# A change to a kernel

A Trainium2 kernel in raw Bass. Each change is traced through the code before it is run; then its result is given, and at the end why.

## The inputs

From the reference program:

~~~python
D_MODEL = 1024
BATCH = 1
SEQ = 512
DEPTH = 2
SSM_WIDTH = D_MODEL // 2
SSM_GROUP = 16
SSM_GROUPS = SSM_WIDTH // SSM_GROUP
SSM_STATE = 64
POOL_WIDTH = D_MODEL // 2
POOL_WINDOWS = (2, 4, 8, 16)
POOL_GROUP = POOL_WIDTH // len(POOL_WINDOWS)
HEAD_DIM = 64
N_HEADS = (D_MODEL // 2) // HEAD_DIM
N_KV_HEADS = 2
GQA_GROUP = N_HEADS // N_KV_HEADS
ATTN_WIDTH = N_HEADS * HEAD_DIM
KV_WIDTH = N_KV_HEADS * HEAD_DIM
BRANCH_WIDTH = D_MODEL // 2
N_BRANCH = 3
CMP_BLOCK = 32
CMP_STRIDE = 16
CMP_HIDDEN = 256
SEL_BLOCK = 64
SEL_TOP = 16
WINDOW = 512
Q_BLOCK = 64
ROPE_THETA = 10000.0
FF_HIDDEN = -(-8 * D_MODEL // (3 * 256)) * 256
DEEPNORM_ALPHA = (2 * DEPTH) ** 0.25
DEEPNORM_BETA = (8 * DEPTH) ** -0.25
LN_EPS = 1e-5
NEG = -1e30
IN_SIZES = (SSM_WIDTH, POOL_WIDTH, ATTN_WIDTH) + (KV_WIDTH,) * 6 + (3 * N_HEADS, N_BRANCH * D_MODEL)
IN_WIDTH = sum(IN_SIZES)
IN_OFFSETS = tuple(sum(IN_SIZES[:i + 1]) for i in range(len(IN_SIZES) - 1))
~~~

The reference program's inputs, by name, type and shape:

~~~text
x: float32 [1, 512, 1024]
positions: int32 [1, 512]
w_in: float32 [2, 1024, 5400]
ssm_a_re: float32 [2, 32, 64]
ssm_a_im: float32 [2, 32, 64]
ssm_log_dt: float32 [2, 32]
ssm_b_re: float32 [2, 32, 64, 16]
ssm_b_im: float32 [2, 32, 64, 16]
ssm_c_re: float32 [2, 32, 16, 64]
ssm_c_im: float32 [2, 32, 16, 64]
ssm_d: float32 [2, 512]
ssm_w_glu: float32 [2, 512, 1024]
pool_w: float32 [2, 4, 128, 128]
pool_scale: float32 [2, 512]
cmp_pos: float32 [2, 2, 32, 64]
cmp_w1: float32 [2, 2, 2048, 256]
cmp_b1: float32 [2, 2, 256]
cmp_w2: float32 [2, 2, 256, 64]
w_branch: float32 [2, 3, 512, 1024]
w_out: float32 [2, 1024, 1024]
ln_g: float32 [2, 2, 1024]
ln_b: float32 [2, 2, 1024]
ffn_w_in: float32 [2, 1024, 5632]
ffn_w_out: float32 [2, 2816, 1024]
~~~

## The kernel

This version passes the check below. Parts that the changes do not touch are left out, as marked.

~~~python
import math
from contextlib import ExitStack
import numpy as np
import concourse.bass as bass
from concourse import mybir
D, S, L, P = 1024, 512, 2, 128
KD = D // P
FF = 2816
KF = FF // P
HD, CH, NCMP, CSTR = 64, 256, 31, 16
NP = 32
SG, SC, SN = 32, 16, 64
TAP, NCH = 8, S // 8
GP = SG // 2
# ... lines 15 to 17 left out
SCALE = HD ** -0.5
# ... lines 19 to 24 left out
NA1, NA2, NB1, NB2, NGL, NC, NO, NF, NG = 6, 4, 2, 4, 4, 10, KD, 2 * KF, KF
# ... lines 26 to 35 left out
NSLAB = OG + NG
ACT_OUTS = OGL
DGL, DC, DF = 0, 8, 40
DVE_OUTS = DF + NF
# ... lines 40 to 47 stand in the diff
CN = {}
_at = 0
for _n, _w in (("ident", P), ("rot", P), ("dmask", P), ("cadd", 4 * NP), ("c01", 4 * NP), ("icnt", 64), ("inv", 1), ("sum4", 24), ("sgn", 1)):
    CN[_n] = (_at, _at + _w)
    _at += _w
NCN = _at
def build_program(nc, wstream, w1s, smalls, norms, consts, xin, pos, out):
# ... lines 55 to 59 left out
    ADD, SUB, MUL, MAX, MIN = ALU.add, ALU.subtract, ALU.mult, ALU.max, ALU.min
    scr_u = nc.dram_tensor("scratch_u", (4, SC, 8, TAP, NCH), f32).ap()
    scr_x = nc.dram_tensor("scratch_x", (P, 4, D), f32).ap()
    scr_k = nc.dram_tensor("scratch_k", (4, SC, 8, 2 * P), f32).ap()
    base = -(-nc.sbuf_base // 32) * 32
    used = {}
    def place(name, at, shape, dt=f32):
        n = 1
        for d in shape[1:]:
            n *= d
        used[name] = (at, at + n)
        return nc.alloc_sbuf_tensor_at(name, shape, dt, offset=base + 4 * at)
    top = [0]
    def own(name, shape, dt=f32):
        n = 1
        for d in shape[1:]:
            n *= d
        n = -(-n // 8) * 8
        t = place(name, top[0], shape, dt)
        top[0] += n
        return t
    xf_at = top[0]
    top[0] += KD * S
    xh = own("xh", [P, KD, S], f32r)
    xl = own("xl", [P, KD, S], f32r)
    raw = own("raw", [P, 2, 1024])
    whi = own("whi", [P, 2, 1024], f32r)
    wlo = own("wlo", [P, 2, 1024], f32r)
    big_at = top[0]
    top[0] += 2 * KF * S
    hh = place("hh", big_at, [P, KF, S], f32r)
    hl = place("hl", big_at + KF * S, [P, KF, S], f32r)
    gates = place("gates", big_at, [P, 16, S])
    whi_end = place("whi_end", big_at, [P, 3, 1024], f32r)
    wlo_end = place("wlo_end", big_at + 3072, [P, 3, 1024], f32r)
    xt = place("xt", xf_at, [P, 4, D])
    w1 = place("w1", big_at, [P, 2, 16 * CH])
    nsh = place("nsh", big_at + 8192, [P, 4, S], f32r)
    nsl = place("nsl", big_at + 10240, [P, 4, S], f32r)
    plh = place("plh", xf_at, [P, 4, S], f32r)
    pll = place("pll", xf_at + 2048, [P, 4, S], f32r)
    glh = place("glh", big_at + 16384, [P, 4, S], f32r)
    gll = place("gll", big_at + 18432, [P, 4, S], f32r)
    upool = place("upool", big_at + 20480, [P, 4, S])
    ys_at = top[0]
    ysh = own("ysh", [P, 4, S], f32r)
    ysl = own("ysl", [P, 4, S], f32r)
    mgh = place("mgh", ys_at, [P, KD, S], f32r)
    mgl = place("mgl", big_at + 12288, [P, KD, S], f32r)
    cos_t = own("cos_t", [P, S])
    sin_t = own("sin_t", [P, S])
    kv_at = top[0]
# ... lines 112 to 118 stand in the diff
    vct = own("vct", [2 * NP, P])
    gq = own("gq", [P, 4, 24])
    tiny = own("tiny", [P, 64])
# ... lines 122 to 127 stand in the diff
        nonlocal at
        t = place(name, at, shape)
        at += -(-int(np.prod(shape[1:])) // 8) * 8
        return t
    eph = more("eph", [P, 2, GP, NCH])
    r8m = more("r8m", [P, GP, NCH])
    lam = more("lam", [P, 2, 9, GP])
    php = more("php", [P, 2, 9, GP])
# ... lines 136 to 141 stand in the diff
    tb = more("tb", [P, 576])
    gqt = place("gqt", at, [P, S])
    bch = place("bch", at, [P, 2, GP, SC])
    at += S
    assert at <= big_at + 20480, at - big_at
    at = big_at + 4096
    srot = more("srot", [P, 2, 4, NCH])
    gsc = more("gsc", [P, 2, 4, NCH])
    y8 = more("y8", [P, 4, 8, SC])
    assert at <= big_at + 6144
    yfm = place("yfm", big_at + 6144, [P, 4, S])
    at = xf_at
    vmat = more("vmat", [P, 2, 4, TAP * SC])
    vt = more("vt", [P, 2, 4, P])
    wmat = more("wmat", [P, 2, 4, 9 * SC])
    u8 = more("u8", [P, 8, NCH])
    assert at <= xf_at + 4096
    at = big_at + 8192
    toep_b = more("toep_b", [P, 8, P])
    wmat_b = more("wmat_b", [P, 2, 4, 9 * SC])
    u8_b = more("u8_b", [P, 8, NCH])
    assert at <= big_at + 8192 + 6 * S
    vmat_b = place("vmat_b", big_at + 2048, [P, 2, 4, TAP * SC])
    u8_d = place("u8_d", big_at + 8192 + 6 * S, [P, 8, NCH])
    vmats = (vmat, vmat_b)
    toeps, wmats, u8s = (toep, toep_b), (wmat, wmat_b), (u8, u8_b, u8_c, u8_d)
    ksh = place("ksh", used["toep"][0], [P, 2, S])
    ksh_c = place("ksh_c", big_at + 20480, [P, S])
    ygt = place("ygt", used["toep"][0], [P, S])
    kam = place("kam", ys_at, [SC, 8, P])
    skip = place("skip", ys_at + 1024, [SC, SG, SC])
    at = ys_at
    zpm = more("zpm", [P, 2, 2, S // 2])
    z2 = more("z2", [P, 2, 2, S // 2])
    zb = more("zb", [P, 2, 2, S])
    assert at <= ys_at + 4096
    sct = place("sct", ys_at + 2048, [P, 4, 256])
    hid = place("hid", big_at + 20480 + 1024, [P, 4, 2 * NP])
    hgt = place("hgt", big_at + 20480 + 1280, [P, 4, 2 * NP])
    hidt = place("hidt", big_at + 20480 + 1536, [P, CH])
# ... lines 182 to 189 stand in the diff
    qsh_b = more("qsh_b", [P, S])
    qraw_a = place("qraw_a", big_at + 11776, [P, S])
# ... lines 192 to 204 stand in the diff
    plb = place("plb", xf_at + 2048, [P, 4, S])
    gt = place("gt", kv_at, [P, S])
    gv = place("gv", kv_at + 512, [P, S])
    acc = place("acc", kv_at, [P, 2, S])
    tmp = place("tmp", kv_at + 1024, [P, 2, S])
    tg2 = place("tg2", big_at + 20480, [P, 2, S])
# ... lines 211 to 218 left out
    with ctx:
        ps = ctx.enter_context(nc.psum_tensor("ps", [P, 8, S], f32))
        def sem(name):
            return ctx.enter_context(nc.semaphore(name))
        raw_loaded = [sem("raw_loaded_even"), sem("raw_loaded_odd")]
        hi_ready, lo_ready, slab_done = sem("hi_ready"), sem("lo_ready"), sem("slab_done")
        act_out_freed, dve_out_freed = sem("act_out_freed"), sem("dve_out_freed")
        x_in = [sem("x_in_%d" % g) for g in range(4)]
        x_hi, x_ready = sem("x_hi"), sem("x_ready")
        consts_in, small_head_in, small_in = sem("consts_in"), sem("small_head_in"), sem("small_in")
        w1_in = [sem("w1_keys_in"), sem("w1_values_in")]
        rope_arg, rope_done = sem("rope_arg"), sem("rope_done")
        toep_zero = sem("toep_zero")
        qgate_psum, qgate_copied, qgate_tok, qgate_tanh = (sem(n) for n in ("qgate_psum", "qgate_copied", "qgate_tok", "qgate_tanh"))
        k_shifted, krot_done = [sem("k_rope_shifted"), sem("k_cmp_shifted")], sem("krot_done")
        vtok_psum, vtok_ready = sem("vtok_psum"), sem("vtok_ready")
        z_perm, z_ready = sem("z_perm"), sem("z_ready")
        z2_in = [sem("z2_keys_in"), sem("z2_values_in")]
        hid_tok, hid_copied, hid_psum, hid_biased, hid_ready = (
            sem(n) for n in ("hid_tok", "hid_copied", "hid_psum", "hid_biased", "hid_ready"))
        kc_psum, kc_ready = sem("kc_psum"), sem("kc_ready")
        masks_ready = sem("masks_ready")
        gelu_arg, gelu_tanh = sem("gelu_arg"), sem("gelu_tanh")
        dt_ready, angle_ready, sincos_ready = (sem(n) for n in ("dt_ready", "angle_ready", "sincos_ready"))
        lam_ready, eph_ready = (sem(n) for n in ("lam_ready", "eph_ready"))
        u_stored, u8_in = sem("u_stored"), [sem("u8_in_%d" % j) for j in range(4)]
        mats_even_ready, vt_psum, vt_ready, ka_psum, ka_copied, k_stored, k_zeroed = (
            sem(n) for n in ("mats_even_ready", "vt_psum", "vt_ready", "ka_psum", "ka_copied", "k_stored", "k_zeroed"))
        mats_ready = [mats_even_ready, sem("mats_odd_ready")]
        vmat_ready = sem("vmat_ready")
        toep_in = [sem("toep_in_even"), sem("toep_in_odd")]
# ... lines 250 to 255 stand in the diff
            sem(n) for n in ("s_psum", "s_max", "s_exp", "s_ratio", "p_first", "p_second", "s_tpsum", "pt_first", "pt_second", "o_psum", "o_hi", "o_ready"))
        pool_ready, mix_psum, mix_hi_ready, mix_ready = sem("pool_ready"), sem("mix_psum"), sem("mix_hi_ready"), sem("mix_ready")
        glu_tanh, glu_raw, glu_hi, glu_ready = sem("glu_tanh"), sem("glu_raw"), sem("glu_hi"), sem("glu_ready")
        mg_tanh, mg_raw, mg_hi, mg_ready = sem("mg_tanh"), sem("mg_raw"), sem("mg_hi"), sem("mg_ready")
        t_psum, ln_var, ln_sd, ln_scalars, ln_first, ln_second, xt_psum, ln_x = (
            sem(n) for n in ("t_psum", "ln_var", "ln_sd", "ln_scalars", "ln_first", "ln_second", "xt_psum", "ln_x"))
        ff_tanh, ff_raw, ff_hi, ff_ready = sem("ff_tanh"), sem("ff_raw"), sem("ff_hi"), sem("ff_ready")
        x_stored, x_back = sem("x_stored"), sem("x_back")
        out_done = sem("out_done")
# ... lines 265 to 281 left out
        def sbank(i):
            return 4 if i % 2 == 0 else 0
        def turned_at(i, kv):
            n = P * (i % 8 // 2 + 1)
            return (2, n * kv) if n <= S // 2 else (2 + kv, 0)
# ... lines 287 to 290 left out
        def att_bufs(j):
            return qraws[j % 2], qsh_b if j else qsh_a, pc_b if j else pc_a
        def smv(name, *shape):
            a, b = SM[name]
            v = sm[:, a:b]
# ... lines 296 to 301 left out
        def par_c(name, j):
            return smv(name, GP, SC)[:, 4 * j:4 * j + 4, :]
        def over(tab, q, n, j):
            return tab[:, q, 0:n, 4 * j:4 * j + 4].rearrange("p t g -> p g t").unsqueeze(3).to_broadcast([P, 4, n, SC])
# ... lines 306 to 354 left out
        def _(pool):
            def wait(signal, value):
                pool.drain()
                pool.wait_ge(signal, value)
                pool.tensor_tensor(carry[:, 0:1], carry[:, 1:2], carry[:, 1:2], ADD)
            head = 3 * GP
            def load_head(l):
                pool.dma_start(sm[:, 0:head], smalls[l, :, 0:head]).then_inc(small_head_in, 16)
            def load_small(l):
                pool.dma_start(sm[:, head:NSM], smalls[l, :, head:NSM]).then_inc(small_in, 16)
# ... lines 365 to 368 left out
            wait(x_in[3], 16)
            pool.dma_start(cn[:, :], consts).then_inc(consts_in, 16)
            pool.dma_start(kro[:, 0, :].bitcast(i32), pos.partition_broadcast(P)).then_inc(consts_in, 16)
            pool.dma_start(nrm[:, :, :], norms).then_inc(consts_in, 16)
            load_small(0)
            for j in range(4):
                pool.dma_start(scr_k[j, :, :, 0:P], toep[0:SC, :, :]).then_inc(k_zeroed, 16)
            def tt(o, a, b, op):
                return pool.tensor_tensor(o, a, b, op)
            def cmul(orr, oi, ar, ai, br, bi, t1, t2):
                tt(t1, ar, br, MUL)
                tt(t2, ai, bi, MUL)
                pool.drain()
                tt(orr, t1, t2, SUB)
                pool.drain()
                tt(t1, ar, bi, MUL)
                tt(t2, ai, br, MUL)
                pool.drain()
                return tt(oi, t1, t2, ADD)
            for l in range(L):
                if l:
                    wait(mix_ready, l * 4 + 1)
                    load_head(l)
                    load_small(l)
                wait(sincos_ready, l + 1)
# ... lines 394 to 397 left out
                for w in (1, 2, 4):
                    lo, n = slice(1, w + 1), slice(w + 1, 2 * w + 1)
# ... lines 400 to 407 left out
                while 2 * w < NCH:
# ... lines 409 to 411 left out
                    old, new = slice(0, w), slice(w, 2 * w)
                    cmul(eph[:, 0, :, new], eph[:, 1, :, new], eph[:, 0, :, old], eph[:, 1, :, old],
                         bc(st[:, 12, :], 2, w), bc(st[:, 13, :], 2, w), r8m[:, :, 0:w], r8m[:, :, w:2 * w])
                    pool.drain()
# ... lines 416 to 421 stand in the diff
                    q, q_shift, _ = att_bufs(j)
                    for a in range(0, P, HD):
                        h = HD // 2
                        pool.dma_start(q_shift[a:a + h, :], q[a + h:a + HD, :]).then_inc(q_shifted, 16)
                        pool.dma_start(q_shift[a + h:a + HD, :], q[a:a + h, :]).then_inc(q_shifted, 16)
# ... lines 427 to 429 left out
                for t in range(4):
                    wait(slab_done, l * NSLAB + OC + 15 + t + 3)
                    pool.dma_start(xt[:, t, :], (scr_x if l else xin)[:, t, :]).then_inc(x_back, 16)
        @block.tensor
        def _(pe):
            def products(bank, slot, blocks, hi, lo, first=True, last=True):
                for i, (blk, k) in enumerate(blocks):
                    wh = whi[:, slot, blk * P:blk * P + P]
                    wl = wlo[:, slot, blk * P:blk * P + P]
                    pe.matmul(ps[:, bank, :], wh, hi[:, k, :], start=first and i == 0, stop=False)
                    pe.matmul(ps[:, bank, :], wh, lo[:, k, :], start=False, stop=False)
                    m = pe.matmul(ps[:, bank, :], wl, hi[:, k, :], start=False, stop=last and i == len(blocks) - 1)
                return m
            def x_slab(h, c, bank, freed, o):
                pe.wait_ge(lo_ready, h * 2 + (c + 3))
                pe.wait_ge(freed, o)
                products(bank, c % 2, [(k, k) for k in range(KD)], xh, xl).then_inc(slab_done, 1)
            def x_quarter(n, half, g, x_before):
                cols = slice(2 * P * half, 2 * P * half + 2 * P)
                dst = ps[:, 4 + n % 2, cols]
                pe.wait_ge(x_ready, x_before + 4 * half + g + 1)
                for k in (2 * g, 2 * g + 1):
# ... lines 452 to 457 left out
                    m = pe.matmul(dst, wl, xh[:, k, cols], start=False, stop=k == KD - 1)
                return m
            def residual(n, fh):
                if n % 2 == 0 and fh == 0:
                    pe.wait_ge(x_back, (n // 2 + 1) * 64)
                for t in range(4):
                    for m in range(4):
                        pe.matmul(ps[:, tile_bank(fh, t), P * m:P * m + P], xt[:, t, P * (4 * fh + m):P * (4 * fh + m) + P], ident,
# ... lines 466 to 550 left out
            ident = cnv("ident")
            for l in range(L):
# ... lines 553 to 562 left out
                wg = smv("wg", KD, 32)
# ... lines 564 to 583 left out
                pe.wait_ge(krot_done, l * 3 + 3)
# ... lines 585 to 599 left out
                def s5_kernels(b, j):
                    if j:
                        pe.wait_ge(ka_copied, b)
                    pe.wait_ge(mats_ready[j % 2], l * 2 + (j // 2 + 1))
                    for q in range(2):
                        for g in range(4):
                            for par in range(2):
                                rows = slice(64 * par, 64 * par + 64)
# ... lines 608 to 624 left out
                def s5_outputs(b, j):
# ... lines 626 to 641 left out
                    for gp in range(4):
                        for q in range(2):
                            for par in range(2):
                                rows = slice(64 * par, 64 * par + 64)
# ... lines 646 to 665 left out
                for i in range(2):
                    for j in range(2):
                        rows = slice(64 * j, 64 * j + 2 * NP)
                        m = pe.transpose(ps[:, 6 + j, 2 * NP * i:2 * NP * i + 2 * NP], hidt[rows, P * i:P * i + P], ident[rows, rows])
# ... lines 670 to 676 left out
                w2 = smv("w2", 4, HD)
                for h in range(2):
                    for m2 in range(2):
                        pe.matmul(ps[64 * h:64 * h + 64, 6, 0:NCMP], w2[:, m2, :], hgt[:, m2, NP * h:NP * h + NCMP],
                                  start=m2 == 0, stop=m2 == 1)
                for h in range(2):
                    for m2 in range(2):
                        m = pe.matmul(ps[NP * h:NP * h + NCMP, 7, 0:HD], hgt[:, 2 + m2, NP * h:NP * h + NCMP], w2[:, 2 + m2, :],
                                      start=m2 == 0, stop=m2 == 1)
                m.then_inc(kc_psum, 1)
# ... lines 687 to 703 left out
                def compressed_scores(j, bank):
                    q = att_bufs(j)[0]
                    for t in range(4):
                        m = pe.matmul(ps[:, bank, 2 * NP * t:2 * NP * t + 2 * NP], q[:, P * t:P * t + P], kct[:, :], start=True, stop=True)
                    m.then_inc(cs_psum, 1)
                def compressed_turned(j):
                    pc = att_bufs(j)[2]
                    for t in range(4):
                        m = pe.transpose(ps[0:2 * NP, 3, P * t:P * t + P], pc[:, t, :, :].rearrange("p v n -> p (v n)"), ident)
                    m.then_inc(cs_tpsum, 1)
# ... lines 714 to 725 stand in the diff
                def turned(i):
                    t = i % 8 // 2
                    pe.wait_ge(p_first, l * 32 + (i + 1))
                    pe.wait_ge(p_second, l * 32 + (i + 1))
# ... lines 730 to 736 stand in the diff
                    if i % 8 == 0:
                        pe.wait_ge(o_ready, l * 4 + (j + 1))
                    pe.wait_ge(pt_first, l * 32 + (i + 1))
                    if t > 1:
                        pe.wait_ge(pt_second, l * 16 + (4 * j + (i % 8 - 3)))
                    for k in range(t + 1):
                        for kv in range(2):
                            pe.matmul(ps[64 * kv:64 * kv + 64, 7, P * t:P * t + P], vtok[:, br, k, 64 * kv:64 * kv + 64],
                                      probt[:, i % 2, kv, P * k:P * k + P], start=i % 8 == 0 and k == 0, stop=False)
                    if i % 8 == 3:
                        pe.wait_ge(cs_tready, l * 4 + (j + 1))
                    if br and t:
# ... lines 749 to 753 left out
                def part_slab(n, k0, k1):
                    if k0 == 0:
                        pe.wait_ge(lo_ready, l * NSLAB + (n + 3))
                        pe.wait_ge(act_out_freed, ao + (n + 2))
                    m = products(6, n % 2, [(k, k) for k in range(k0, k1)], xh, xl, k0 == 0, k1 == KD)
                    if k1 == KD:
# ... lines 760 to 765 stand in the diff
                pe.wait_ge(act_out_freed, b1_evicted(10))
                pe.wait_ge(x_state_taken, l * 4 + 4)
                scores(1)
                pe.wait_ge(yfm_in, l * 4 + 3)
                part_slab(OB1 + 11, 0, KD)
                def mix(g):
# ... lines 772 to 775 left out
                    pe.matmul(ps[:, mix_bank(g), :], smv("wpool", 4, P)[:, g, :], pla[:, g, :], start=True, stop=True).then_inc(mix_psum, 1)
                for i in range(32):
# ... lines 778 to 781 left out
                    if u == 6 and j < 3:
                        pe.wait_ge(q_ready, l * 4 + (j + 3))
# ... lines 784 to 818 left out
                for c in range(2 * NC):
                    q, pr = c % 5, c // 5
                    first = do + DC + 8 * pr
                    bank = (0, 2, 0, 1, 2)[q]
# ... lines 823 to 834 left out
                    products(bank + 1, c % 2, four_up, hi, lo).then_inc(slab_done, 1)
# ... lines 836 to 846 left out
        def _(act):
            def split_hi(h, c):
                act.wait_ge(raw_loaded[c % 2], (h + (c // 2 + 1)) * 16)
                act.wait_ge(slab_done, h * 2 + (c + 1))
                act.activation(whi[:, c % 2, :], raw[:, c % 2, :], ACT.Copy).then_inc(hi_ready, 1)
            def split_end_hi(c, slot, free):
                act.wait_ge(raw_loaded[c % 2], (c // 2 + 1) * 16)
                act.wait_ge(slab_done, free + 3)
                act.activation(whi_end[:, slot, :], raw[:, c % 2, :], ACT.Copy).then_inc(hi_ready, 1)
            def split_next_hi(c, free):
                act.wait_ge(raw_loaded[c % 2], (c // 2 + 1) * 16)
                act.wait_ge(slab_done, free + 3)
                act.activation(whi[:, c % 2, :], raw[:, c % 2, :], ACT.Copy).then_inc(hi_ready, 1)
# ... lines 860 to 928 left out
            for q in range(4):
                act.wait_ge(x_in[q], 16)
                act.activation(x_blocks(xh, q), x_part(xt, q), ACT.Copy).then_inc(x_hi, 1)
# ... lines 932 to 934 left out
            for l in range(L):
# ... lines 936 to 939 left out
                def a1_out(i):
                    slab_out(hl_ + i // 2, i % 2)
                    act.activation(pa[:, i, :], ps[:, i % 2 if i > 1 else 4 + i, :], ACT.Copy).then_inc(act_out_freed, 1)
# ... lines 943 to 949 left out
                act.activation(st[:, 0, :], smv("ldt"), ACT.Exp).then_inc(dt_ready, 1)
# ... lines 951 to 984 left out
                act.activation(gqt[:, :], ps[:, 7, :], ACT.Copy).then_inc(qgate_copied, 1)
# ... lines 986 to 1017 left out
                def load_toep(b, j):
                    act.wait_ge(k_stored, b * 16 + 16)
                    rows = scr_k[j].rearrange("c g x -> (c g) x")
# ... lines 1021 to 1028 left out
                act.activation(gq[:, :, :].rearrange("p t c -> p (t c)"), ps[:, 7, 0:96], ACT.Tanh, scale=0.5).then_inc(qgate_tanh, 1)
# ... lines 1030 to 1038 left out
                for j in range(2):
                    rows = slice(64 * j, 64 * j + 2 * NP)
# ... lines 1041 to 1051 left out
                def y_back(b, j, bank):
                    act.wait_ge(yt_psum, b + 1)
                    act.activation(yfm[:, j, :].rearrange("p (h t n) -> p h t n", h=2, t=4),
                                   ps[:, bank, :].rearrange("p (t h n) -> p h t n", h=2, t=4), ACT.Copy).then_inc(yfm_in, 1)
                def b1_split(i):
                    split_hi(hl_ + OB1 // 2, i)
                def u_out(i, n, bank):
                    slab_out(hl_, n)
                    act.activation(upool[:, i, :], ps[:, bank, :], ACT.Copy).then_inc(act_out_freed, 1)
                def gate_out(g, n, bank):
                    slab_out(hl_, n)
                    act.activation(gates[:, g, :], ps[:, bank, :], ACT.Tanh, scale=0.5).then_inc(act_out_freed, 1)
                def query_out(j, n, bank):
                    slab_out(hl_, n)
                    act.activation(att_bufs(j)[0][:, :], ps[:, bank, :], ACT.Copy, scale=SCALE).then_inc(act_out_freed, 1)
                def b1_out(i):
                    n, bank = OB1 + i, 6 if i == 11 else b1_bank(i)
                    if i == 9:
                        query_out(0, n, bank)
                    elif i < 8 and i % 2 == 0:
                        u_out(i // 2, n, bank)
                    else:
                        gate_out({8: 6, 10: 4, 11: 5}.get(i, i // 2), n, bank)
                a2_out(3)
                act.wait_ge(hid_psum, l + 1)
                b1 = smv("b1")
                for i in range(4):
                    x = act.activation(hid[:, i, :], ps[:, 6 + i // 2, 2 * NP * (i % 2):2 * NP * (i % 2) + 2 * NP], ACT.Identity, bias=b1[:, i:i + 1])
# ... lines 1080 to 1083 left out
                act.activation(hgt[:, :, :], hgt[:, :, :], ACT.Tanh, scale=GELU_B).then_inc(gelu_tanh, 1)
# ... lines 1085 to 1114 left out
                def compressed_exp(j):
                    act.wait_ge(cs_shift, l * 4 + (j + 1))
                    pc = att_bufs(j)[2]
                    act.activation(pc[:, :, :, :], pc[:, :, :, :], ACT.Exp).then_inc(cs_exp, 1)
                def exps(i):
# ... lines 1120 to 1133 stand in the diff
                    act.activation(nsh[:, j, :], ps[:, 7, :], ACT.Copy).then_inc(o_hi, 1)
                compressed_exp(0)
                exps(0)
                exps(1)
                scale(0)
                b1_out(11)
                def mix_hi(g):
                    act.wait_ge(mix_psum, l * 4 + (g + 1))
                    act.activation(plh[:, g, :], ps[:, mix_bank(g), :], ACT.Copy, scale=smv("psc")[:, g:g + 1]).then_inc(mix_hi_ready, 1)
                for i in range(32):
# ... lines 1144 to 1147 left out
                    if u < 4:
                        act.activation(probt[:, i % 2, :, 0:w], ps[:, 2, 0:2 * w].rearrange("p (v n) -> p v n", v=2), ACT.Copy).then_inc(pt_first, 1)
                    else:
                        act.activation(probt[:, i % 2, 0, 0:w], ps[:, 2, 0:w], ACT.Copy).then_inc(pt_first, 1)
# ... lines 1152 to 1155 left out
                    if i < 31:
                        scale(i + 1)
# ... lines 1158 to 1165 left out
                    if u == 1:
# ... lines 1167 to 1171 left out
                        act.activation(ygt[:, :], ygt[:, :], ACT.Tanh, scale=GELU_B).then_inc(gelu_tanh, 1)
                    if u == 0 and j:
                        compressed_exp(j)
                    if u == 2:
                        act.wait_ge(cs_tpsum, b + 1)
                        act.activation(pct[:, :], ps[0:2 * NP, 3, :], ACT.Copy).then_inc(cs_tready, 1)
                        act.wait_ge(ygelu_ready, b + 1)
                        act.activation(ysh[:, j, :].rearrange("p (n t) -> p n t", t=TAP), ygt[:, :].rearrange("p (t n) -> p n t", n=NCH), ACT.Copy, scale=0.5)\
                           .then_inc(ys_hi, 1)
                    if j < 3 and at and k1 == KD:
# ... lines 1182 to 1188 left out
                with act.Fori(0, NGL // 2) as i:
                    h = hl_ + OGL // 2 + i
                    for c in range(2):
                        split_hi(h, c + 1)
                        slab_out(h, c)
                        act.activation(gt[:, :], ps[:, 2 * c + 1, :], ACT.Tanh, scale=0.5).then_inc(glu_tanh, 1)
                        act.wait_ge(glu_raw, l * 4 + i * 2 + (c + 1))
                        act.activation(glh[:, ds(i * 2 + c, 1), :].rearrange("p a n -> p (a n)"), gv[:, :], ACT.Copy, scale=0.5).then_inc(glu_hi, 1)
                def merged_hi(pr):
                    act.wait_ge(mg_raw, l * 4 + pr + 1)
                    act.activation(mgh[:, 2 * pr:2 * pr + 2, :], acc[:, :, :], ACT.Copy, scale=0.5 / ALPHA).then_inc(mg_hi, 1)
# ... lines 1200 to 1213 left out
                def ff_pairs(h, i, first):
                    for c in range(4):
                        if not first or c == 3:
                            split_hi(h, c + 1)
                        if c % 2 == 0:
                            slab_out(h, c)
                            act.activation(ft[:, c // 2, :], ps[:, f_bank(first, c), :], ACT.Tanh, scale=0.5).then_inc(ff_tanh, 1)
# ... lines 1221 to 1232 left out
        def _(dve):
            def split_lo(h, c):
                dve.wait_ge(hi_ready, h * 2 + (c + 1))
                dve.tensor_tensor(wlo[:, c % 2, :], raw[:, c % 2, :], whi[:, c % 2, :].bitcast(f32), SUB).then_inc(lo_ready, 1)
            def split_end_lo(c, slot):
                dve.wait_ge(hi_ready, c + 1)
                dve.tensor_tensor(wlo_end[:, slot, :], raw[:, c % 2, :], whi_end[:, slot, :].bitcast(f32), SUB).then_inc(lo_ready, 1)
            def slab_out(h, c):
                dve.wait_ge(slab_done, h * 2 + (c + 3))
            def tt(o, a, b, op):
                return dve.tensor_tensor(o, a, b, op)
# ... lines 1244 to 1302 left out
            def last_scalars(t):
# ... lines 1304 to 1310 left out
                dve.tensor_scalar(xt[:, t, 0:S], ps[:, tile_bank(0, t), :], lnmv[:, t, 0:1], lnrs[:, t:t + 1], SUB, MUL).then_inc(ln_first, 1)
# ... lines 1312 to 1319 left out
            def halves(n, half, g, rt, last):
# ... lines 1321 to 1333 left out
                tt(block_view(xl, half, g), x, hi.bitcast(f32), SUB).then_inc(x_ready, 1)
# ... lines 1335 to 1367 left out
            dve.memset(tiny[:, 0:1], 0.0).then_inc(lo_ready, 2)
            dve.memset(tiny[:, 1:2], 0.0).then_inc(slab_done, 2)
            dve.memset(tiny[:, 2:3], 0.0).then_inc(act_out_freed, 2)
            dve.memset(tiny[:, 3:4], 0.0).then_inc(dve_out_freed, 4)
            dve.memset(tiny[:, 5:6], 0.0).then_inc(o_ready, 1)
            dve.memset(tiny[:, 6:7], 0.0).then_inc(mix_ready, 1)
            dve.memset(tiny[:, 7:8], 0.0).then_inc(y8_ready, 1)
            dve.memset(tiny[:, 8:9], 0.0).then_inc(q_ready, 1)
            dve.memset(tiny[:, 9:10], 0.0).then_inc(mg_tanh, 1)
# ... lines 1377 to 1383 left out
            def signed_phases():
                cosine_phase(sin_t[:, :], cos_t[:, :])
                dve.tensor_scalar(sin_t[:, :], sin_t[:, :], cnv("sgn"), None, MUL).then_inc(rope_arg, 1)
                dve.tensor_copy(identb[:, :], cnv("ident")).then_inc(masks_ready, 1)
# ... lines 1388 to 1390 left out
            for q in range(4):
# ... lines 1392 to 1395 left out
                tt(xl[:, v[0], v[1]].rearrange(four, j=P), x, xh[:, v[0], v[1]].rearrange(four, j=P).bitcast(f32), SUB).then_inc(x_ready, 2)
# ... lines 1397 to 1399 left out
            for l in range(L):
# ... lines 1401 to 1426 left out
                for n, i in enumerate((2, 0, 1)):
# ... lines 1428 to 1431 left out
                    if i < 2:
                        tt(kro[:, i, :], rt1[:, :], rt2[:, :], ADD).then_inc(krot_done, 1)
                    else:
                        v = "p (m e) -> p m e"
                        tt(zpm[:, 0, :, :].rearrange("p e m -> p m e"), rt1[:, :].rearrange(v, e=2), rt2[:, :].rearrange(v, e=2), ADD)\
                            .then_inc(krot_done, 1)
                    dve.drain()
                    if i == 2:
                        dve.memset(tiny[:, 0:1], 0.0).then_inc(z_perm, 1)
# ... lines 1441 to 1455 left out
                def input_blocks():
                    dve.drain()
                    t1, t2 = ta[:, 0:256].rearrange("p (g c) -> p g c", g=GP), tb[:, 0:256].rearrange("p (g c) -> p g c", g=GP)
                    cmul(bch[:, 0, :, :], bch[:, 1, :, :], bc(coef[:, 0, :], 2, SC), bc(coef[:, 1, :], 2, SC),
                         smv("bre", GP, SC), smv("bim", GP, SC), t1, t2)
                def input_mats(b, j):
# ... lines 1462 to 1468 left out
                    vmat, g4 = vmats[j % 2], slice(4 * j, 4 * j + 4)
                    t1, t2 = ta[:, 0:512].rearrange(v4, g=4, c=SC), tb[:, 0:512].rearrange(v4, g=4, c=SC)
                    cmul(vmat[:, 0, :, :].rearrange("p g (t c) -> p g t c", c=SC), vmat[:, 1, :, :].rearrange("p g (t c) -> p g t c", c=SC),
                         over(lam, 0, 8, j), over(lam, 1, 8, j), taps(bch[:, 0, g4, :], 8), taps(bch[:, 1, g4, :], 8), t1, t2).then_inc(vmat_ready, 1)
                def output_mats(b, j):
# ... lines 1474 to 1477 left out
                    t1, t2 = ta[:, :].rearrange(v4, g=4, c=SC), tb[:, :].rearrange(v4, g=4, c=SC)
                    cmul(wmat[:, 0, :, :].rearrange("p g (t c) -> p g t c", c=SC), wmat[:, 1, :, :].rearrange("p g (t c) -> p g t c", c=SC),
                         over(lam, 0, 9, j), over(lam, 1, 9, j), taps(par_c("cre", j), 9), taps(par_c("cim", j), 9), t1, t2, neg_i=True)\
                        .then_inc(mats_ready[j % 2], 1)
                def skips():
                    tt(skip[:, :, :], bc(cnv("ident")[0:SC, 0:SC], 1, SG), bc(smv("dsk")[0:SC, :], 2, SC), MUL)
                dve.memset(zb[:, :, 1, S - 8:S], 0.0)
                dve.wait_ge(small_in, (l + 1) * 16)
                def add_positions(j):
                    dve.wait_ge(z2_in[j], (l + 1) * 64)
                    z = z2[:, j, :, :].rearrange("p h n -> p (h n)")
                    for a in range(2):
                        n = S - 8 * a
                        x = tt(zb[:, j, a, 0:n].rearrange("p (n t) -> p n t", t=8), z[:, 8 * a:S].rearrange("p (n t) -> p n t", t=8),
                               bc(smv("pos")[:, 16 * j + 8 * a:16 * j + 8 * a + 8], 1, n // 8), ADD)
# ... lines 1493 to 1503 left out
                a2_lo(3)
                skips()
                output_mats(l * 4, 0)
                def b1_lo(i):
# ... lines 1508 to 1516 stand in the diff
                    if j == 0:
                        dve.wait_ge(eph_ready, l + 1)
                    dve.wait_ge(x_state_psum, b + 1)
                    xs = [ps[:, 1, 4 * NCH * q:4 * NCH * (q + 1)] for q in range(2)]
# ... lines 1521 to 1550 left out
                dve.wait_ge(kc_psum, l + 1)
                for h in range(2):
                    rows = slice(HD * h, HD * h + HD)
                    dve.tensor_scalar(kct[rows, NP * h:NP * h + NCMP], ps[rows, 6, 0:NCMP], 0.5, None, MUL)
                for h in range(2):
                    rows = slice(NP * h, NP * h + NCMP)
                    x = dve.tensor_scalar(vct[rows, HD * h:HD * h + HD], ps[rows, 7, 0:HD], 0.5, None, MUL)
# ... lines 1558 to 1569 left out
                def rope(j):
                    q, q_shift, _ = att_bufs(j)
                    if j == 0:
                        dve.wait_ge(qrot_psum, l + 1)
                    else:
# ... lines 1575 to 1588 stand in the diff
                def over_heads(name):
                    return cnv(name).rearrange("p (t n) -> p t n", n=NP).unsqueeze(2).to_broadcast([P, 4, 2, NP])
                def compressed_in(j, bank):
                    dve.wait_ge(cs_psum, l * 4 + (j + 1))
                    pc = att_bufs(j)[2]
                    tt(pc[:, :, :, :], ps[:, bank, 0:8 * NP].rearrange("p (t v n) -> p t v n", v=2, n=NP), over_heads("cadd"), ADD).then_inc(cs_taken, 1)
                def compressed_shift(j):
                    pc = att_bufs(j)[2]
# ... lines 1597 to 1599 left out
                    tt(pc[:, :, :, :], pc[:, :, :, :], per_column(mc), SUB).then_inc(cs_shift, 1)
                def compressed_scale(j):
                    pc = att_bufs(j)[2]
# ... lines 1603 to 1612 left out
                def max_part(i):
                    n = P * (i % 8 // 2 + 1)
                    dve.wait_ge(s_psum, l * 32 + (i + 1))
                    dve.tensor_reduce(tiny[:, 28 + 8 * (i % 3):30 + 8 * (i % 3)], ps[:, sbank(i):sbank(i) + 2, 0:n], AX.X, MAX,
                                      negate=True).then_inc(s_max, 1)
                def scale(i):
                    j, t, br = i // 8, i % 8 // 2, i % 2
                    n = P * (t + 1)
                    sums, rat = tiny[:, 30 + 8 * (i % 3):32 + 8 * (i % 3)], tiny[:, 52 + 2 * (i % 3):54 + 2 * (i % 3)]
                    dve.wait_ge(s_exp, l * 32 + (i + 1))
                    dve.reciprocal(rat, sums)
# ... lines 1624 to 1630 stand in the diff
                def gelu_in(j):
                    dve.wait_ge(yfm_in, l * 4 + (j + 1))
                    y = yfm[:, j, :]
                    tt(ygt[:, :], y, y, MUL)
# ... lines 1635 to 1639 left out
                    dve.wait_ge(gelu_tanh, l * 5 + (j + 2))
                    dve.scalar_tensor_tensor(ygt[:, :], ygt[:, :], 1.0, yfm[:, j, :], ADD, MUL).then_inc(ygelu_ready, 1)
                def gelu_low(j):
                    dve.wait_ge(ys_hi, l * 4 + (j + 1))
# ... lines 1644 to 1650 stand in the diff
                max_part(0)
                split_lo(hl_, OAT)
                max_part(1)
                scale(0)
# ... lines 1655 to 1660 left out
                def pool_means(g):
# ... lines 1662 to 1665 left out
                    dve.scalar_tensor_tensor(pla[:, g, w:S], v[:, w:S], 1.0 / w, upool[:, g, w:S], MUL, SUB)
                    dve.drain()
                    return tt(pla[:, g, 0:w], v[:, 0:w], upool[:, g, 0:w], SUB)
                def mix_low(g):
                    dve.wait_ge(mix_hi_ready, l * 4 + (g + 1))
                    dve.scalar_tensor_tensor(pll[:, g, :], ps[:, mix_bank(g), :], smv("psc")[:, g:g + 1], plh[:, g, :].bitcast(f32), MUL, SUB)\
                       .then_inc(mix_ready, 1)
                for i in range(32):
# ... lines 1674 to 1678 left out
                    if i < 31:
                        scale(i + 1)
                    if u == 0 and j:
                        heads_low(j - 1)
                    if i < 30:
                        max_part(i + 2)
# ... lines 1685 to 1690 stand in the diff
                        if j:
                            compressed_scale(j)
                        gelu_in(j)
                    if u == 2:
                        gelu_out(j)
# ... lines 1696 to 1703 stand in the diff
                    if j == 1 and u in (2, 5, 6, 7):
                        pool_sums(1 if u < 7 else 2, {2: 1, 5: 2, 6: 3, 7: 2}[u])
                    if j == 2 and u in (2, 3):
                        pool_sums(u, 3)
# ... lines 1708 to 1717 left out
                with dve.Fori(0, NGL // 2) as i:
                    h = hl_ + OGL // 2 + i
                    for c in range(2):
# ... lines 1721 to 1725 left out
                        dve.scalar_tensor_tensor(gll[:, o, :].rearrange("p a n -> p (a n)"), gv[:, :], 0.5,
                                                 glh[:, o, :].rearrange("p a n -> p (a n)").bitcast(f32), MUL, SUB).then_inc(glu_ready, 1)
                        dve.drain()
                        dve.memset(tiny[:, 0:1], 0.0).then_inc(dve_out_freed, 2)
                def low_parts(pr):
                    dve.wait_ge(mg_hi, l * 4 + pr + 1)
                    dve.scalar_tensor_tensor(mgl[:, 2 * pr:2 * pr + 2, :], acc[:, :, :], 0.5 / ALPHA, mgh[:, 2 * pr:2 * pr + 2, :].bitcast(f32), MUL, SUB)\
# ... lines 1733 to 1771 left out
                def ff_pairs(h, i, first):
                    for c in range(4):
# ... lines 1774 to 1779 left out
                        else:
# ... lines 1781 to 1785 left out
                            dve.scalar_tensor_tensor(hl[:, o, :].rearrange("p a n -> p (a n)"), fb[:, p, :], 0.5 / ALPHA,
                                                     hh[:, o, :].rearrange("p a n -> p (a n)").bitcast(f32), MUL, SUB).then_inc(ff_ready, 1)
                            dve.drain()
                            dve.memset(tiny[:, 0:1], 0.0).then_inc(dve_out_freed, 2)
# ... lines 1790 to 1794 left out
def packed(v):
# ... lines 1796 to 1801 left out
    for l in range(L):
# ... lines 1803 to 1836 left out
        br = [w_br[l, 0], w_br[l, 1], w_br[l, 2][heads]]
# ... lines 1838 to 1843 left out
        def by_tokens(w):
            rows = w.reshape(-1, 2, P, 2, 4, P).transpose(3, 0, 2, 1, 4, 5)
# ... lines 1846 to 1855 left out
    sm = np.zeros((L, P, NSM), f)
# ... lines 1857 to 1868 left out
    dsk = np.zeros((L, P, SG), f)
# ... lines 1870 to 1874 left out
    wg = np.zeros((L, P, KD, 32), f)
# ... lines 1876 to 1924 left out
~~~

## The check

Each version is built for the chip and then run in the instruction-level simulator with its race detector on. The run must end, and the outputs must be finite and agree with the reference within bounds. A version can fail by a data race, a semaphore race, a deadlock, NaN or inf, wrong values, a read of memory that it has not written, or a refusal by the build. The simulator fills memory that was never written with NaN and refuses most reads of bytes that still belong to an earlier tile.

## Change 1, to the kernel above

~~~diff
--- before.py
+++ after.py
@@ -40,8 +40,8 @@
 SM = {}
 _at = 0
 for _n, _w in (("are", GP), ("aim", GP), ("ldt", GP), ("bre", GP * SC), ("bim", GP * SC), ("cre", GP * SC),
-               ("cim", GP * SC), ("dsk", SG), ("psc", 4), ("b1", 4), ("wg", KD * 32), ("wpool", 4 * P),
-               ("w2", 4 * HD), ("pos", 2 * SC)):
+               ("cim", GP * SC), ("psc", 4), ("b1", 4), ("wpool", 4 * P), ("wg", KD * 32),
+               ("w2", 4 * HD), ("pos", 2 * SC), ("dsk", SG)):
     SM[_n] = (_at, _at + _w)
     _at += _w
 NSM = _at
@@ -112,7 +112,6 @@
     kro = own("kro", [P, 2, S])
     vtok = own("vtok", [P, 2, 4, P])
     toep = own("toep", [P, 8, P])
-    sm = own("sm", [P, NSM])
     nrm = own("nrm", [P, L, 32])
     cn = own("cn", [P, NCN])
     kct = own("kct", [P, 2 * NP])
@@ -122,6 +121,7 @@
     carry = own("carry", [1, 8])
     identb = own("identb", [P, P], mybir.dt.bfloat16)
     dmaskb = own("dmaskb", [P, P], mybir.dt.bfloat16)
+    sm = own("sm", [P, NSM])
     pa = place("pa", big_at + 8192, [P, 10, S])
     at = big_at + 8192 + 10 * S
     def more(name, shape):
@@ -136,6 +136,7 @@
     coef = more("coef", [P, 2, GP])
     rp = more("rp", [P, 9, GP])
     st = more("st", [P, 16, GP])
+    at = big_at + 17408
     u8_c = more("u8_c", [P, 8, NCH])
     hst = more("hst", [P, 2, 4, NCH + 1])
     ta = more("ta", [P, 576])
@@ -182,8 +183,10 @@
     rt1 = place("rt1", big_at + 20480 + 512, [P, S])
     rt2 = place("rt2", big_at + 20480 + 1024, [P, S])
     at = big_at + 12288
-    prob = more("prob", [P, 3, 2, S])
+    prob = more("prob", [P, 2, 2, S])
     probt = more("probt", [P, 2, 2, S])
+    kh_b = place("kh_b", at, [P, 2, S], f32r)
+    at += 2 * S
     pct = more("pct", [2 * NP, S])
     pc_b = more("pc_b", [P, 4, 2, NP])
     qraw_b = more("qraw_b", [P, S])
@@ -192,13 +195,16 @@
     qsh_a = place("qsh_a", big_at + 3584, [P, S])
     pc_a = place("pc_a", big_at + 10880, [P, 4, 2, NP])
     qraws = (qraw_a, qraw_b)
-    qhi = place("qhi", big_at + 19200, [P, S], f32r)
-    qlo = place("qlo", big_at + 19712, [P, S], f32r)
-    qhi_b = place("qhi_b", used["nsh"][0] + 3 * S, [P, S], f32r)
-    qlo_b = [place("qlo_b%d" % n, used["nsl"][0] + n * S, [P, S], f32r) for n in (2, 3)]
-    qhis, qlos = (qhi, qhi_b, qhi, qhi_b), (qlo, qlo_b[0], qlo, qlo_b[1])
-    krh = place("krh", used["sm"][0] + SM["bre"][0], [P, 2, S], f32r)
-    krl = place("krl", used["kro"][0], [P, 2, S], f32r)
+    q_a0 = place("q_a0", big_at + 19200, [P, S], f32r)
+    q_b0 = place("q_b0", big_at + 19712, [P, S], f32r)
+    q_a1 = place("q_a1", used["nsh"][0] + 3 * S, [P, S], f32r)
+    q_b1 = [place("q_b1_%d" % n, used["nsl"][0] + n * S, [P, S], f32r) for n in (2, 3)]
+    q_parts = ((q_a0, q_b0), (q_a1, q_b1[0]), (q_a0, q_b0), (q_a1, q_b1[1]))
+    kh_a = place("kh_a", used["sm"][0] + SM["bre"][0], [P, 2, S], f32r)
+    kl_a = place("kl_a", used["kro"][0], [P, 2, S], f32r)
+    kl_b = place("kl_b", used["sm"][0] + SM["wg"][0], [P, 2, S], f32r)
+    kro_b = place("kro_b", used["kl_b"][0], [P, 2, S])
+    k_high, k_low = (kh_a, kh_b), (kl_a, kl_b)
     qt1 = place("qt1", used["toep"][0] + S, [P, S])
     assert at <= big_at + 20480
     pla = place("pla", xf_at, [P, 4, S])
@@ -250,6 +256,7 @@
         x_state_psum, x_state_taken, h_ready, y_psum, y8_ready, yt_psum, yfm_in = (sem(n) for n in ("x_state_psum", "x_state_taken", "h_ready", "y_psum", "y8_ready", "yt_psum", "yfm_in"))
         ygelu_ready, ys_hi, ys_ready = sem("ygelu_ready"), sem("ys_hi"), sem("ys_ready")
         qrot_psum, q_shifted, q_ready = sem("qrot_psum"), sem("q_shifted"), sem("q_ready")
+        keys_split, keys_moved = sem("keys_split"), sem("keys_moved")
         cs_psum, cs_taken, cs_shift, cs_exp, cs_ready, cs_tpsum, cs_tready = (
             sem(n) for n in ("cs_psum", "cs_taken", "cs_shift", "cs_exp", "cs_ready", "cs_tpsum", "cs_tready"))
         s_psum, s_max, s_exp, s_ratio, p_first, p_second, s_tpsum, pt_first, pt_second, o_psum, o_hi, o_ready = (
@@ -416,6 +423,13 @@
                 pool.tensor_copy(r8m[:, :, :], bc(rp[:, 8, :], 2, NCH))
                 pool.drain()
                 pool.memset(r8m[:, :, 0:1], 0.0).then_inc(eph_ready, 1)
+                wait(krot_done, l * 3 + 3)
+                pool.wait_ge(kc_psum, l + 1)
+                pool.wait_ge(mats_ready[0], l * 2 + 1)
+                for rows in (slice(0, HD), slice(HD, P)):
+                    pool.dma_start(kro_b[rows, :, :], kro[HD:P, :, :]).then_inc(keys_moved, 16)
+                wait(keys_moved, l * 48 + 32)
+                pool.dma_start(kro[HD:P, :, :], kro[0:HD, :, :]).then_inc(keys_moved, 16)
                 def shift_q(j):
                     slab = first_slab(j - 1)
                     wait(act_out_freed, l * ACT_OUTS + 2 + (slab + 1))
@@ -714,12 +728,10 @@
                 def scores(i):
                     t, br = i % 8 // 2, i % 2
                     n = P * (t + 1)
-                    qh, ql = qhis[i // 8], qlos[i // 8]
-                    for a, b in ((qh, krh), (ql, krh), (qh, krl)):
-                        for kv in range(2):
-                            rows = slice(64 * kv, 64 * kv + 64)
-                            pe.matmul(ps[:, sbank(i) + kv, 0:n], a[rows, P * t:P * t + P], b[rows, br, 0:n],
-                                      start=a is qh and b is krh, stop=False)
+                    for kv in range(2):
+                        q = q_parts[i // 8][kv]
+                        for k in (k_high[kv], k_low[kv]):
+                            pe.matmul(ps[:, sbank(i) + kv, 0:n], q[:, P * t:P * t + P], k[:, br, 0:n], start=k is k_high[kv], stop=False)
                     for kv in range(2):
                         m = pe.matmul(ps[:, sbank(i) + kv, P * t:n], identb[:, :], dmaskb[:, :], start=False, stop=True)
                     m.then_inc(s_psum, 1)
@@ -730,7 +742,7 @@
                     for k in range(t + 1):
                         for kv in range(2):
                             bank, at = turned_at(i, kv)
-                            m = pe.transpose(ps[:, bank, at + P * k:at + P * k + P], prob[:, i % 3, kv, P * k:P * k + P], ident)
+                            m = pe.transpose(ps[:, bank, at + P * k:at + P * k + P], prob[:, i % 2, kv, P * k:P * k + P], ident)
                     m.then_inc(s_tpsum, 1)
                 def weighted(i):
                     j, t, br = i // 8, i % 8 // 2, i % 2
@@ -760,6 +772,7 @@
                         m.then_inc(slab_done, 1)
                 pe.wait_ge(ka_copied, l * 4 + 4)
                 pe.wait_ge(masks_ready, 2)
+                pe.wait_ge(keys_split, l + 1)
                 pe.wait_ge(q_ready, l * 4 + 2)
                 compressed_scores(0, 3)
                 scores(0)
@@ -1120,14 +1133,14 @@
                     n = P * (i % 8 // 2 + 1)
                     act.wait_ge(s_max, l * 32 + (i + 1))
                     for kv in range(2):
-                        x = act.activation(prob[:, i % 3, kv, 0:n], ps[:, sbank(i) + kv, 0:n], ACT.Exp,
+                        x = act.activation(prob[:, i % 2, kv, 0:n], ps[:, sbank(i) + kv, 0:n], ACT.Exp,
                                            bias=tiny[:, 28 + 8 * (i % 3) + kv:29 + 8 * (i % 3) + kv],
                                            accum_out=tiny[:, 30 + 8 * (i % 3) + kv:31 + 8 * (i % 3) + kv])
                     x.then_inc(s_exp, 1)
                 def scale(i):
                     n = P * (i % 8 // 2 + 1)
                     act.wait_ge(s_ratio, l * 32 + (i + 1))
-                    act.activation(prob[:, i % 3, 0, 0:n], prob[:, i % 3, 0, 0:n], ACT.Copy, scale=tiny[:, 52 + 2 * (i % 3):53 + 2 * (i % 3)])\
+                    act.activation(prob[:, i % 2, 0, 0:n], prob[:, i % 2, 0, 0:n], ACT.Copy, scale=tiny[:, 52 + 2 * (i % 3):53 + 2 * (i % 3)])\
                        .then_inc(p_first, 1)
                 def heads_out(j):
                     act.wait_ge(o_psum, l * 4 + (j + 1))
@@ -1508,9 +1521,14 @@
                     split_lo(hl_ + OB1 // 2, i)
                 def key_parts():
                     dve.drain()
-                    dve.tensor_copy(krh[:, :, :], kro[:, :, :])
-                    dve.drain()
-                    tt(krl[:, :, :], kro[:, :, :], krh[:, :, :].bitcast(f32), SUB)
+                    dve.wait_ge(keys_moved, l * 48 + 48)
+                    whole = (kro, kro_b)
+                    for v in range(2):
+                        dve.tensor_copy(k_high[v][:, :, :], whole[v][:, :, :])
+                    dve.drain()
+                    for v in range(2):
+                        x = tt(k_low[v][:, :, :], whole[v][:, :, :], k_high[v][:, :, :].bitcast(f32), SUB)
+                    x.then_inc(keys_split, 1)
                 def scan(b, j):
                     g4 = slice(4 * j, 4 * j + 4)
                     dve.drain()
@@ -1575,14 +1593,21 @@
                         dve.wait_ge(q_shifted, l * 192 + 64 * j)
                     tt(qt1[:, :], q[:, :], cos_t[:, :], MUL)
                     tt(q_shift[:, :], q_shift[:, :] if j else ps[:, 5, :], sin_t[:, :], MUL)
-                def query_parts(j):
+                def query_high(j):
                     q, q_shift, _ = att_bufs(j)
                     dve.drain()
                     tt(q[:, :], qt1[:, :], q_shift[:, :], ADD)
                     dve.drain()
-                    dve.tensor_copy(qhis[j][:, :], q[:, :])
-                    dve.drain()
-                    tt(qlos[j][:, :], q[:, :], qhis[j][:, :].bitcast(f32), SUB).then_inc(q_ready, 1)
+                    for v in range(2):
+                        rows = slice(HD * v, HD * v + HD)
+                        dve.tensor_copy(q_parts[j][v][rows, :], q[rows, :])
+                def query_low(j):
+                    q = att_bufs(j)[0]
+                    dve.drain()
+                    for v in range(2):
+                        rows, other = slice(HD * v, HD * v + HD), slice(HD - HD * v, P - HD * v)
+                        x = tt(q_parts[j][v][other, :], q[rows, :], q_parts[j][v][rows, :].bitcast(f32), SUB)
+                    x.then_inc(q_ready, 1)
                 mc, sc, al = tiny[:, 0:8], tiny[:, 8:16], tiny[:, 16:24]
                 def per_column(x):
                     return x.rearrange("p (t v) -> p t v", v=2).unsqueeze(3).to_broadcast([P, 4, 2, NP])
@@ -1624,7 +1649,7 @@
                     dve.drain()
                     tt(rat, rat, gq[:, t, 6 * j + 1 + br:6 * j + 5 + br:3], MUL).then_inc(s_ratio, 1)
                     dve.drain()
-                    dve.tensor_scalar(prob[:, i % 3, 1, 0:n], prob[:, i % 3, 1, 0:n], rat[:, 1:2], None, MUL).then_inc(p_second, 1)
+                    dve.tensor_scalar(prob[:, i % 2, 1, 0:n], prob[:, i % 2, 1, 0:n], rat[:, 1:2], None, MUL).then_inc(p_second, 1)
                 def heads_low(j):
                     dve.wait_ge(o_hi, l * 4 + (j + 1))
                     tt(nsl[:, j, :], ps[:, 7, :], nsh[:, j, :].bitcast(f32), SUB).then_inc(o_ready, 1)
@@ -1644,7 +1669,8 @@
                     dve.scalar_tensor_tensor(ysl[:, j, :].rearrange("p (n t) -> p n t", t=TAP), ygt[:, :].rearrange("p (t n) -> p n t", n=NCH), 0.5,
                                              ysh[:, j, :].rearrange("p (n t) -> p n t", t=TAP).bitcast(f32), MUL, SUB).then_inc(ys_ready, 1)
                 rope(0)
-                query_parts(0)
+                query_high(0)
+                query_low(0)
                 scan(l * 4 + 3, 3)
                 compressed_in(0, 3)
                 compressed_shift(0)
@@ -1685,6 +1711,8 @@
                     if u == 0 and j:
                         compressed_in(j, 3)
                         compressed_shift(j)
+                    if u == 5 and j < 3:
+                        query_low(j + 1)
                     if k0 == 0 and at < 3:
                         split_lo(hl_, first_slab(j) + at + 1)
                     if u == 1:
@@ -1696,8 +1724,8 @@
                     if u == 3 and j < 3:
                         rope(j + 1)
                     if u == 4 and j < 3:
-                        query_parts(j + 1)
-                    if u == 5:
+                        query_high(j + 1)
+                    if u == 6:
                         gelu_low(j)
                     if j == 0 and u in (2, 3, 6, 7):
                         pool_sums(0, u - 2 if u < 4 else u - 4)
~~~

### Trace

1. The hunks in order.
- SM order: `wpool` now precedes `wg`, and `dsk` is last.
- `sm` becomes the last `own`.
- `at = big_at + 17408` is inserted before `u8_c`.
- `prob` goes from 3 slots to 2, and `kh_b` takes the freed 1024 words.
- `qhi/qlo` become `q_a*/q_b*`, `krh/krl` become `kh_a/kl_a`, and `kl_b` and `kro_b` lie from `wg` on.
- New semaphores are `keys_split` and `keys_moved`.
- Pool gains three DMAs with waits on `krot_done`, `kc_psum` and `mats_ready[0]`.
- `scores` uses 128-row operands; `turned`, `exps` and both `scale`s index `i % 2`; PE waits on `keys_split`.
- `key_parts` is rewritten, `query_parts` is split into high (u=4) and low (u=5), and `gelu_low` moves to u=6.

2. SM offsets: are, aim, ldt take 0..48, bre..cim take 48..1072, psc and b1 end at 1080, wpool at 1592, wg at 1848, w2 at 2104, pos at 2136, dsk at 2168. `kh_a` (1024 words from 48) ends at 1072, sparing psc. `kl_b` covers 1592..2616: wg, w2, pos, dsk and 448 words beyond `sm`. No printed `own` follows `sm`, so those words belong to nobody.

3. Does it fit? Words: three x buffers 12288, raw/whi/wlo 6144, big 22528, ys 4096, cos/sin 1024, kro/vtok/toep 3072, nrm 64, cn 736, kct 64, vct 128, gq 96, tiny 64, carry 8, identb and dmaskb 256. `sm` starts at 50568. `kl_b` ends at 53184 words = 212736 bytes. The Trainium skill's SBUF page gives about 208 KiB usable, 212992 bytes. 256 bytes remain for whatever `base` adds above the reserve. Its value is not printed, so the sum fits only narrowly.

4. Big region: `more` starts at 13312. eph ends at 15360, r8m 16384, lam 16672, php 16960, coef 16992, rp 17136, st 17392. The jump to 17408 goes forward. u8_c ends at 17920, hst 18440, ta 19016, tb 19592, the shared gqt/bch at 20104, below 20480. New `prob` is 12288..14336, `probt` ..16384, `kh_b` ..17408. pct starts at 17408 and qsh_b ends at 19200, where `q_a0` starts. All asserts hold.

5. Does `kh_b` destroy lam, st or rp too early? Pool reads rp and st before `eph_ready`, and its key DMAs come later. DVE writes `kh_b` only after `keys_moved`. lam is read by `input_mats` and `output_mats` on DVE. The old `krh` already overwrote `cim`, so `key_parts` follows the last `output_mats`. Its call line is left out, as are most of scan's lines.

6. Does `probt`, now over the end of eph and all of r8m, clash with `scan(l * 4 + 3, 3)`? DVE runs that scan before `max_part(0)`. ACT's exps wait on `s_max`, and the probt copies come later still. Closed by `act.wait_ge(s_max, ...)`.

7. Pool DMAs overwrite live parameters?
- wg: read by PE before its `krot_done` wait, hence before the kc matmuls; the skill's tensor page says matmuls complete in program order.
- w2: its last reader carries `m.then_inc(kc_psum, 1)`.
- pos: read by `add_positions`, which feeds the hidden layer and so kc.
- dsk: `skips()` stands before `output_mats(l * 4, 0)` on DVE, whose increment makes `mats_ready[0]` l*2+1.

The three waits cover the four fields. psc, b1 and wpool lie outside.

8. `keys_moved` counts: layer 0 has two DMAs to 32, wait 32, third to 48. Layer 1 goes 80, then 96. Each wait demands the full sum of everything issued so far, so the shared-semaphore hazard of partial increments does not arise. The third DMA overwrites `kro[HD:P]`, the source of the first two, only after `wait(keys_moved, l * 48 + 32)`. DVE waits l*48+48.

9. Cyclic wait? Pool waits for kc_psum after `eph_ready` is already sent, and shift_q comes afterwards for blocks 1 to 3. DVE's `key_parts` waits for Pool, which waits for kc, which needs DVE's hidden GELU. If `key_parts` stood before that GELU this would hang. The call is left out. It must follow all `output_mats`, while DVE's printed `wait_ge(kc_psum)` comes after only `output_mats(l * 4, 0)` among printed calls; nothing printed closes a cycle.

10. Contents: `kro_b` holds key head 1 in both halves, `kro` then head 0 in both. For v=0, `rows` 0:64 take the high query and `other` = 64:128 the low. For v=1, `rows` are 64:128 and `other` = 0:64. The product with k_high gives (qh+ql)·kh, and with k_low (qh+ql)·kl. That is the old sum plus the small ql·kl, so slightly nearer exact. All 128 rows of every operand are written.

11. DVE legality: both inputs of query_low's `tt` start in the same quadrant, so the two-SBUF-input hazard is absent; only the output starts elsewhere. Drains separate copy from subtraction in `key_parts` and `query_low`. `kl_b` is computed in place over `kro_b` at equal addresses, element by element, on one engine.

12. Query buffers: j=2 writes `q_a0/q_b0` at i=12, after max_part(7) has seen block 0's last scores. j=3 writes `q_a1` and `q_b1_3` at i=20; block 1's scores ended at 15. `q_b1_3` is at 11776, the address of `qraw_a`, last read for block 2 by compressed_scores(2), which compressed_in(2) awaited at i=16. heads_low(2), at i=24, writes nsl 2, last used by block 1.

13. `q_ready` now comes at u=5. PE waits for l*4+j+3 at u=6. At iteration 8j+5 DVE has done max_part(8j+7), which needs no new queries, so it reaches query_low. At the end, j<3 guards both sides. `gelu_low` at u=6 still precedes `gelu_in(j+1)` at the next u=1, the next writer of `ygt`.

14. Two prob slots: exps(2) writes slot 0, read by turned(0). ACT's order opens exps(0), exps(1), scale(0), then iteration 0 copies turned scores into `probt`, which must follow s_tpsum 1, then scale(1). DVE runs max_part(i+2) after scale(i+1). The line calling exps(i+2) is left out. If it follows the probt copy, as DVE's order suggests, slots i and i+2 never coexist: at i=15 exps(17) follows turned(15), at i=29 exps(31) follows turned(29). DVE's half is ordered through `p_second` and PE.

15. In scores each bank opens with start on k_high[kv], then k_low, then the mask with stop. Bank 4 (or 0) and its neighbour are separate groups, so no zero region is shared.

16. Layer 1: `load_small(1)` rewrites kh_a and kl_b after mix_ready 5. `krh` had the same lifetime, and PE reads kl_b in the same `scores` call. DMAs into `kro_b` in layer 1 follow layer 1's kc_psum, hence layer 0's scores.

17. Weighing: no printed line yields a fault. The riskiest new access is the DMA into `kro_b` over wg, w2, pos and dsk, closed by the kc_psum and mats_ready waits. What remains open is the unprinted exps(i+2) position, the key_parts call and the 256-byte margin. The forecast is a pass.

Verdict before the run: it passes the check (chance of passing: 77 in 100).

### Result

The version passed the check. It also gave the right result on a Trainium2 chip.

## Why change 1 passed

A near version read memory that it had not written, or went out of bounds:

~~~text
RuntimeError: Attempt to read data for sbuf tensor kro_b_146 (id: 103) accessed memory that's potentially conflicting with
  - kl_b_145 (line 71, 
~~~

From that version to this one:

~~~diff
--- before.py
+++ after.py
@@ -424,9 +424,9 @@
                 pool.drain()
                 pool.memset(r8m[:, :, 0:1], 0.0).then_inc(eph_ready, 1)
-                wait(krot_done, l * 3 + 2)
+                wait(krot_done, l * 3 + 3)
                 pool.wait_ge(kc_psum, l + 1)
                 pool.wait_ge(mats_ready[0], l * 2 + 1)
                 for rows in (slice(0, HD), slice(HD, P)):
-                    pool.dma_start(k_low[1][rows, :, :].bitcast(f32), kro[HD:P, :, :]).then_inc(keys_moved, 16)
+                    pool.dma_start(kro_b[rows, :, :], kro[HD:P, :, :]).then_inc(keys_moved, 16)
                 wait(keys_moved, l * 48 + 32)
                 pool.dma_start(kro[HD:P, :, :], kro[0:HD, :, :]).then_inc(keys_moved, 16)
~~~

The place where this could most easily break is the duplicated key data. `kro_b` and `kl_b` are two names for the same bytes, since `kro_b` is placed at `used["kl_b"][0]`. `key_parts` reads them through `whole = (kro, kro_b)`.

In the passing version the first two Pool DMAs write `kro_b[rows, :, :]`. DVE waits for `keys_moved` at `l * 48 + 48` and reads under the name that was filled. Only afterwards does it overwrite the bytes as `k_low[1]`.

The near version filled them through `k_low[1][rows, :, :].bitcast(f32)`, which is `kl_b`, and read them as `kro_b`. The message names exactly that pair: a read of `kro_b_146` conflicting with `kl_b_145`. The deciding rule, from the message, is that the simulator refuses most reads of bytes under a tensor other than the one that last wrote them, even at equal addresses.

The `krot_done` change from `+ 2` to `+ 3` does not explain the message. The printed `pool.wait_ge(kc_psum, l + 1)` already covered it, because PE waits for `krot_done` at `l * 3 + 3` before the matmul that increments `kc_psum`.

The parameters beneath `kl_b` are protected by the `kc_psum` and `mats_ready[0]` waits.

The trace in hindsight. The forecast was right. Steps 7, 8 and 10 decided it: the overwritten parameters are finished with, the DMA counts are full sums (32, 48, then 80, 96), and the two halves hold the right heads.

A gap is the name rule. Step 11 notes that `kl_b` is computed over `kro_b`, but no step says that the DMA must write under the name `kro_b`.

Steps 5, 9 and 14 rested on left-out lines: the `key_parts` call and the position of `exps(i + 2)`. Step 16 leaned on the old lifetime of `krh`. The pass settles the `key_parts` deadlock doubt and shows that the build accepts the 256-byte margin. The simulator and chip runs showed no fault from the two-slot `prob`.

To carry over. When a change lays a DMA-filled staging tensor over the tensor computed from it, check that the DMA writes the same name that the next read uses, and that every former owner of those bytes has a completion wait before the DMA.
